# A change to a kernel

A Trainium2 kernel in raw Bass. Each change is traced through the code before it is run; then its result is given, and at the end why.

## The inputs

From the reference program:

~~~python
D_MODEL = 1024
BATCH = 1
SEQ = 512
DEPTH = 1
MEM_LEN = 256
FOX_HEADS = 8
FOX_HEAD_DIM = 64
DSA_HEADS = 8
DSA_HEAD_DIM = 64
IDX_HEADS = 8
IDX_DIM = 64
MEM_HEADS = 4
MEM_HEAD_DIM = 128
BRANCH_WIDTH = 512
N_BRANCHES = 3
D_FF = 2816
ROPE_THETA = 10000.0
Q_BLOCK = 128
TOPK_MAX = 256
EPS = 1e-6
SPLIT_SIZES = (
    BRANCH_WIDTH, BRANCH_WIDTH, BRANCH_WIDTH,
    FOX_HEADS,
    BRANCH_WIDTH, DSA_HEAD_DIM, DSA_HEAD_DIM,
    IDX_HEADS * IDX_DIM, IDX_DIM, IDX_HEADS,
    BRANCH_WIDTH,
    N_BRANCHES * D_MODEL,
)
SPLIT_POINTS = tuple(int(v) for v in np.cumsum(SPLIT_SIZES)[:-1])
D_IN = int(sum(SPLIT_SIZES))
D_MIX = D_MODEL
C_CONV = D_MIX // 2
C_POOL = D_MIX - C_CONV
CONV_HEADS = 8
CONV_WIDTH = 31
POOL_WINDOWS = (2, 4, 8, 16)
N_POOL_GROUPS = len(POOL_WINDOWS)
POOL_GROUP = C_POOL // N_POOL_GROUPS
D_IN_2 = 2 * C_CONV + C_POOL
D_FF_2 = ((8 * D_MODEL // 3 + 255) // 256) * 256
RMS_EPS = 1e-6
LN_EPS = 1e-5
_drawn_inputs = setup_inputs
def setup_inputs(seed=0):
    out = dict(first_inputs(seed))
    for name, value in second_inputs(seed + 1).items():
        if name != "x":
            out[name + "_2"] = value
    return out
def setup_inputs(seed=0):
    import zlib
    import numpy as np
    out = dict(_drawn_inputs(seed))
    spreads = {}
    factors = {'ffn1_norm': 4.72,
     'mix_norm': 4.511,
     'mem_norm': 8.0,
     'fox_q_norm': 8.0,
     'fox_k_norm': 8.0,
     'dsa_q_norm': 8.0,
     'dsa_k_norm': 8.0,
     'mem_q_norm': 8.0,
     'mem_k_norm': 8.0,
     'ffn2_norm': 6.614,
     'b_in_2': 38.186,
     'b_dw_2': 20.163,
     'ln_g_2': 84.683,
     'ln_b_2': 200.0,
     'g_mix_2': 8.0,
     's_pool_2': 8.0,
     'g_ffn_2': 8.0}
    for name, (base, spread) in spreads.items():
        noise = np.random.default_rng([zlib.crc32(name.encode()), seed]).standard_normal(out[name].shape)
        drawn = base * np.exp(spread * noise) if base else spread * noise
        out[name] = __import__('jax').numpy.asarray(drawn.astype(out[name].dtype))
    for name, factor in factors.items():
        out[name] = (out[name] * factor).astype(out[name].dtype)
    return out
~~~

## The kernel

This version passes the check below. Parts that the changes do not touch are left out, as marked.

~~~python
from contextlib import ExitStack
import numpy as np
import concourse.bass as bass
from concourse import mybir
ALU = mybir.AluOpType
ACT = mybir.ActivationFunctionType
F32 = mybir.dt.float32
F32R = mybir.dt.float32r
BF16 = mybir.dt.bfloat16
I32 = mybir.dt.int32
P = 128
D = 1024
S = 512
MEM = 256
DK = D // P
BW = 512
BK = BW // P
HEADS = 8
HD = 64
MHEADS = 4
FF = 2816
FC = FF // P
QB = S // P
# ... lines 24 to 27 left out
EPS = 1e-6
# ... lines 29 to 35 left out
RING = 4
LEAD = 2
FIRST = ((0, slice(0, 2 * P)), (0, slice(2 * P, 4 * P)), (1, slice(0, 4 * P)), (0, slice(4 * P, 8 * P)),
# ... lines 39 to 56 left out
U_DN3 = U_GU3 + N_GU
UNITS = U_DN3 + N_DN
STACK = 4
BLOCK = P // STACK
STACKED = (1, 2, 3)
CONV_BLOCKS = len(STACKED) * STACK
# ... lines 63 to 69 stand in the diff
    VEC_COLS[_name] = (sum(n for _, n in VEC_COLS.values()), _n)
NV = sum(n for _, n in VEC_COLS.values())
IN2_STEPS = ["a", "s"] * 4 + ["p"] * 4
WINDOW_OF = (3, 2, 1, 0)
# ... lines 74 to 77 left out
ITEMS = ([("idx", h, q, (q + 1) * P) for q in range(1, QB) for h in range(HEADS)]
         + [("fox", 2 * c + i, q, (q + 1) * P) for c in range(HEADS // 2) for q in range(QB) for i in range(2)]
# ... lines 80 to 102 left out
def build(nc, T):
    ctx = ExitStack()
    with ctx:
        base = [16512]
        def at(name, shape, dt, offset=None):
            size = int(np.prod(shape[1:])) * 4
            if offset is None:
                offset = base[0]
                base[0] += size + (-size) % 32
            return nc.alloc_sbuf_tensor_at(name, shape, dt, offset=offset)
        raw_at = base[0]
        raw = at("raw_weights", [P, RING, DK * P], F32)
        wl = at("weights_low", [P, RING, DK * P], F32R, raw_at)
        wh = at("weights_high", [P, RING, DK * P], F32R)
        h = at("residual", [P, DK, S], F32)
        x_at = base[0]
# ... lines 119 to 122 left out
        hh = at("hidden_high", [P, FC, S], F32R, big)
        hl = at("hidden_low", [P, FC, S], F32R, big + FC * S * 4)
# ... lines 125 to 156 left out
        ident = at("identity", [P, P], F32)
        ones = at("ones", [P, P], F32)
        bd = at("ones_by_head", [P, P], F32)
        cmask = at("causal_mask", [P, S], F32)
        rstd = at("token_factor", [P, S], F32)
        sig = at("glu_gate", [P, 2, S], F32, base[0])
        cos = at("rope_cos", [P, S], F32)
        sin = at("rope_sin", [P, S], F32)
# ... lines 165 to 171 stand in the diff
        forget = at("log_forget", [P, 2, QB, HEADS], F32)
# ... lines 173 to 178 stand in the diff
        mask_h = at("causal_mask_half", [P, P], BF16, big + 28 * K2 + 1536)
        assert base[0] <= 229368, base[0]
        def v(name, c=0):
            o = VEC_COLS[name][0] + c
            return vec[:, o:o + 1]
# ... lines 184 to 192 left out
        mem_rstd = at("mem_token_factor", [P, MEM], F32, big + 41 * K2)
        sq_high = [at(f"square_high{i}", [P, S], F32R, big + (42 + i) * K2) for i in range(2)]
        sq_low = [at(f"square_low{i}", [P, S], F32R, t_at + (3 + i) * K2) for i in range(2)]
        bd_r = at("ones_by_head_rounded", [P, P], F32R, big + 27 * K2 + 1024)
# ... lines 197 to 203 stand in the diff
        def sem(name):
            if name not in sems:
                sems[name] = ctx.enter_context(nc.semaphore(name))
            return sems[name]
        raw_loaded = [sem(f"raw_loaded{i}") for i in range(RING)]
        high_done, low_done, unit_done = sem("high_done"), sem("low_done"), sem("unit_done")
        t_in, sq_in, halves = [tiles[i] for i in (0, 1, 2, 5)], tiles[3:5], tiles[6:8]
        soft, probs_t, cum = [*tiles[2:5], tiles[8]], tiles[5:7], tiles[8]
        fbias = [tiles[0], tiles[1], cos, sin]
        score_banks = bank[2:5]
        proj, proj2 = [bank[1], bank[0], bank[7]], [bank[0], bank[1], bank[7]]
        pooled = tiles[4:8]
        ln_sq = [tiles[0][:, :], tiles[1][:, :], tiles[2][:, :], tiles[3][:, :]]
        tap_sums, conv_bank, maps = {0: bank[2], 1: bank[4]}, bank[6], [bank[5], bank[4]]
# ... lines 218 to 225 stand in the diff
            return fed(name, m) - DK
        def squares(name):
            return INPUTS.index(name) * (POOL_SQUARES - 1) + (DK - 1) * (name != "mix")
        def totalled(name):
            return DK - 1 + INPUTS.index(name) * (DK - POOL_SQUARES)
        def nth(name):
            return NORMS.index(name) + 1
# ... lines 233 to 252 left out
        for c in range(8):
            SPLITS.setdefault(LAST_READ[c] + 1, []).append(c)
        for c in range(8, 12):
            end = max(p for p in range(IDX_PAIRS, PAIRS) if chunk_id(2 * p) == c) + WEIGH_LAG
# ... lines 257 to 265 stand in the diff
        def gate_unit(g):
            return U_IN + len(IN_STEPS) + g
        def gates_at(n):
            return [g for g in range(GATES) if GATE_STEP[g] + 1 == n]
# ... lines 270 to 275 left out
        def _(sp):
            def first_x(m):
                sp.dma_start(h[:, m, :], T["x_t"][:, m, :]).then_inc(sem(f"x_loaded{m}"), 16)
            def constant(dst, src):
                sp.dma_start(dst[:, :], T[src]).then_inc(sem("constants_loaded"), 16)
            def first_weights(part):
                u, cols = FIRST[part]
# ... lines 283 to 294 left out
            sp.dma_start(raw[:, 2, :], T["weights"][2]).then_inc(raw_loaded[2], 16)
            sp.dma_start(vec[:, DK:], T["vectors"][:, DK:]).then_inc(sem("vectors_loaded"), 16)
            constant(ident, "identity")
            constant(ones, "ones")
            sp.dma_start(raw[:, 3, :], T["weights"][3]).then_inc(raw_loaded[3], 16)
            constant(bd, "ones_by_head")
            constant(cmask, "causal_mask")
            sp.dma_start(pos[:, :], T["positions"]).then_inc(sem("positions_loaded"), 16)
            def weights(first, end):
                with sp.Fori(first, end) as i:
                    for s in range(RING):
                        sp.wait_ge(unit_done, i * RING + (s - RING + 1))
                        sp.dma_start(raw[:, s, :], T["weights"][bass.ds(i * RING + s, 1)].rearrange("a p n -> p (a n)")
                                     ).then_inc(raw_loaded[s], 16)
            weights(1, U_IN2 // RING)
            for u in range(U_IN2 // RING * RING, U_WO2 // RING * RING + 2 * RING):
                sp.wait_ge(unit_done, u - RING + 1)
                sp.dma_start(raw[:, u % RING, :], T["weights"][u]).then_inc(raw_loaded[u % RING], 16)
                for c in STACKED:
                    if u == U_IN2 + 2 * c + 6:
                        sp.wait_ge(sem("glu_done"), c + 1)
                        for b in range(STACK // 2):
# ... lines 317 to 329 stand in the diff
                pool.wait_ge(high_done, u + 1 if i is None else i * RING + (u + 1))
                pool.tensor_tensor(wl[:, u % RING, :], raw[:, u % RING, :], wh[:, u % RING, :].bitcast(F32),
                                   ALU.subtract).then_inc(low_done, 1)
            def low_parts(first, end):
                start, stop = -(-first // RING), end // RING
                for u in range(first, start * RING):
                    low_part(u)
                with pool.Fori(start, stop) as i:
                    for s in range(RING):
# ... lines 339 to 342 left out
            def add_square(total, square):
                pool.tensor_tensor(total, total, square, ALU.add).then_inc(sem("squares_added"), 1)
                added_up[0] += 1
                pool.wait_ge(sem("squares_added"), added_up[0])
            def add_squares(name):
                for m in range(1, POOL_SQUARES):
                    pool.wait_ge(sem("input_square"), fed(name, m))
                    add_square(tiles[0][:, :], tiles[m][:, :])
            pool.wait_ge(sem("first_low"), len(FIRST) + DVE_LOWS - 2)
            pool.sem_inc(low_done, DVE_LOWS)
            pool.wait_ge(sem("squares_totalled"), DK - 1)
            low_parts(DVE_LOWS, U_IN + 2)
            add_squares("mix")
            pool.wait_ge(sem("squares_totalled"), totalled("mix"))
# ... lines 357 to 368 left out
            for g in range(GATES):
# ... lines 370 to 374 left out
                pool.tensor_tensor(gate_slot(g), gate_slot(g), rstd[:, :], ALU.mult).then_inc(sem("gates_scaled"), 1)
# ... lines 376 to 380 left out
            def conv_total(first, c):
                pool.tensor_tensor(tiles[8][:, :], first, conv[:, c, :], ALU.add).then_inc(sem("conv_totalled"), 1)
# ... lines 383 to 386 left out
            conv_total(tiles[8][:, :], 2)
            low_part(U_IN2 + 11)
            pool.wait_ge(sem("conv_done"), 2)
            conv_total(tiles[8][:, :], 3)
# ... lines 391 to 401 stand in the diff
                w = slice(k * P, (k + 1) * P)
                pe.matmul(out, wh[:, u % RING, w], rh, start=start, stop=False)
                pe.matmul(out, wl[:, u % RING, w], rh, start=False, stop=False)
                return pe.matmul(out, wh[:, u % RING, w], rl, start=False, stop=stop)
            def project(u, out, rh, rl, low_at, n=S, inside=None, behind=None, low=low_done):
                pe.wait_ge(low, low_at)
                for k in range(DK):
                    mm = products(out, u, k, rh[:, k, 0:n], rl[:, k, 0:n], k == 0, k == DK - 1)
                    if k == DK - 1:
                        mm.then_inc(unit_done, 1)
                    if k == behind:
                        inside()
            def spread_unit(u, rh, rl, low_at, first=(), held=(None,)):
                pe.wait_ge(low_done, low_at)
# ... lines 416 to 419 left out
                mm.then_inc(unit_done, 1)
            def spread_last(name, u, first, second):
                pe.wait_ge(low_done, u + 2)
                for m in range(DK):
                    mm = products(bank[m][:, :], u, m, *first, False, False)
                    if m == DK - 1:
                        mm.then_inc(unit_done, 1)
                    mm = products(bank[m][:, :], u + 1, m, *second, False, True)
                    mm.then_inc(sem(f"{name}_gathered") if m < DK - 1 else unit_done, 1)
            def pair_start(name, u0, out0, out1):
                for k in range(DK + 3):
                    for unit, out, c in ((u0, out0, k), (u0 + 1, out1, k - 3)):
                        if not 0 <= c < DK:
                            continue
                        if name != "ffn1":
                            if c == 0:
                                pe.wait_ge(low_done, unit + 1)
# ... lines 437 to 440 left out
                        if unit == u0:
                            pe.wait_ge(sem("input_low"), fed(name, c))
                            if c == 0 and name != "ffn1":
                                pe.wait_ge(sem("residual_added"), added(name, 1))
                        mm = products(out, unit, c, xh[:, c, :], xl[:, c, :], c == 0, c == DK - 1)
                        if c == DK - 1:
                            mm.then_inc(unit_done, 1)
                if name != "ffn1":
                    sums(name)
            def sums(name):
                if name == "ffn1":
                    pe.wait_ge(sem("constants_loaded"), 16 * 4)
                pe.wait_ge(sem("squares_totalled"), totalled(name))
# ... lines 454 to 456 left out
                mm.then_inc(sem("norm_sum"), 1)
            def spread_factor(name):
                pe.wait_ge(sem("norm_inverse"), nth(name))
                for b in range(QB):
                    mm = pe.matmul(bank[5][:, b * P:(b + 1) * P], root[:, 1, b:b + 1].to_broadcast([P, P]),
                                   ident[:, :], start=True, stop=True)
                mm.then_inc(sem("norm_spread"), 1)
            def gate_up(name, feed, u0):
                pair_start(feed, u0, bank[0][:, :], bank[1][:, :])
                if feed == "ffn1":
                    project(u0 + 2, bank[2][:, :], xh, xl, len(FIRST) + 1, inside=lambda: sums(feed), behind=DK - 1,
                            low=sem("first_low"))
                    project(u0 + 3, bank[3][:, :], xh, xl, len(FIRST) + 2, inside=lambda: spread_factor(feed), behind=2,
                            low=sem("first_low"))
# ... lines 471 to 478 left out
            def down(name, feed, u0):
                pe.wait_ge(sem(f"{feed}_factor"), 1)
                pe.wait_ge(sem(f"{name}_split"), 3)
                for f in range(2):
                    spread_unit(u0 + f, hh[:, f, :], hl[:, f, :], u0 + f + 1, first=(4, 5, 6, 7, 0, 1, 2, 3) if f == 0 else (), held=(0, f"{name}_banks", FC))
                pe.wait_ge(sem(f"{name}_split"), FC)
                with pe.Fori(0, (FC - 6) // 4) as i:
                    for c in range(4):
                        f = bass.ds(i * 4 + (c + 2), 1)
                        spread_unit(u0 + 2 + c, hh[:, f, :].rearrange("p a n -> p (a n)"),
                                    hl[:, f, :].rearrange("p a n -> p (a n)"), i * 4 + (u0 + c + 3))
                pe.wait_ge(sem(f"{name}_split"), FC + 1)
                for f in range(FC - 4, FC - 2):
                    spread_unit(u0 + f, hh[:, f, :], hl[:, f, :], u0 + f + 1)
                spread_last(name, u0 + FC - 2, (hh[:, FC - 2, :], hl[:, FC - 2, :]), (hh[:, FC - 1, :], hl[:, FC - 1, :]))
# ... lines 494 to 549 left out
                        pe.wait_ge(sem("squares_added"), squares("mix") + DK - 1)
# ... lines 551 to 553 left out
                        mm.then_inc(sem("norm_sum"), 1)
# ... lines 555 to 559 left out
                        mm.then_inc(sem("norm_spread"), 1)
# ... lines 561 to 600 left out
            def scores(p):
                kind, _, _, ext = ITEMS[2 * p]
# ... lines 603 to 607 left out
                parts = 1 if kind == "mem" or ext == P else 2
                size = ext // parts
                for part in range(parts):
                    for n in (2 * p, 2 * p + 1):
                        left, right = score_operands(n)
                        cols = slice(part * size, part * size + size)
                        last = part == parts - 1
# ... lines 615 to 705 left out
            for f in range(N_WO - 2):
                pe.wait_ge(sem("merged_low"), f + 1)
                spread_unit(U_WO + f, mgh[:, f, :], mgl[:, f, :], U_WO + f + 1,
                            first=(6, 7, 0, 1, 2, 3, 4, 5) if f == 0 else (), held=(3, "branches_read", DK))
# ... lines 710 to 739 left out
            def ln_sums():
                pe.wait_ge(sem("conv_totalled"), 3)
                pe.wait_ge(sem("in2_taken"), len(IN2_STEPS) - 2)
                pe.matmul(bank[0][:, :], ones[:, :], tiles[8][:, :], start=True, stop=True).then_inc(sem("ln_summed"), 1)
            def pool_half(first, end):
                for b in range(first, end):
                    u, (k, m) = U_WO2 + b // DK, POOL_HALF[b]
                    if b % DK == 0:
                        pe.wait_ge(low_done, u + 1)
# ... lines 749 to 755 left out
                    if b % DK == DK - 1:
                        mm.then_inc(unit_done, 1)
# ... lines 758 to 778 left out
            mm.then_inc(sem("norm_sum"), 1)
            pool_half(DK, DK + 5)
            pe.wait_ge(sem("norm_inverse"), nth("ln"))
            for b in range(QB):
                mm = pe.matmul(bank[0][:, b * P:(b + 1) * P], root[:, 1, b:b + 1].to_broadcast([P, P]),
                               ident[:, :], start=True, stop=True)
            mm.then_inc(sem("norm_spread"), 1)
            pool_half(DK + 5, 4 * DK)
            for c in range(2):
                pe.wait_ge(sem("mixed_low"), 4 + c + 1)
                spread_unit(U_WO2 + 4 + c, wo2_high[:, c, :], wo2_low[:, c, :], U_WO2 + 4 + c + 1)
# ... lines 790 to 820 stand in the diff
                wait, trip = (lambda c: c) if i is None else (lambda c: i * 4 + c), u // RING + 1
                act.wait_ge(raw_loaded[u % RING], 16 * trip if i is None else i * 16 + 16 * trip)
                if u >= RING or i is not None:
                    act.wait_ge(unit_done, wait(u - RING + 1))
                act.copy(wh[:, u % RING, :], raw[:, u % RING, :]).then_inc(high_done, 1)
            def after(u, i=None):
                if u + LEAD < UNITS:
                    high(u + LEAD, i=i)
            def feed_high(gain, m):
                act.activation(xh[:, m, :], h[:, m, :], ACT.Copy, scale=v(gain, m)).then_inc(sem("input_high"), 1)
# ... lines 831 to 838 stand in the diff
                act.activation(root[:, 0, 0:n], src[:, 0:n], ACT.Sqrt, bias=eps[:, bias:bias + 1], scale=1.0 / count
                               ).then_inc(sem("norm_root"), 1)
            def feed(name, gain, u_last):
                for m in range(DK):
                    act.wait_ge(sem("residual_added"), added(name, m))
                    feed_chunk(name, gain, m)
                    if m == 1:
                        after(u_last)
            def take_gates(n, cast=True):
                for g in gates_at(n):
                    if cast:
                        after(gate_unit(g))
                    act.wait_ge(unit_done, gate_unit(g) + 1)
                    act.copy(gate_slot(g), bank[g % 2][:, :]).then_inc(sem("gates_out"), 1)
            def stepped():
                n_steps = len(IN_STEPS)
                for j in range(n_steps + FLUSH):
# ... lines 856 to 873 left out
                    if 0 <= i < n_steps and IN_STEPS[i] in NORM:
# ... lines 875 to 877 left out
                        act.activation(norm_banks[k % 2][:, 0:n], norm_banks[k % 2][:, 0:n], ACT.Sqrt, bias=eps[:, 0:1],
                                       scale=float(heads(kind)) / P).then_inc(sem("in_rooted"), 1)
                    if j == FORGET_STEP:
# ... lines 881 to 883 left out
                        act.activation(forget[:, 1], forget[:, 1], ACT.Exp, scale=-1.0).then_inc(sem("act_own"), 1)
# ... lines 885 to 899 left out
                    if 0 <= i < n_steps and IN_STEPS[i] in ROPE:
# ... lines 901 to 906 left out
                        half = HD // 2
# ... lines 908 to 911 left out
                    if j == FORGET_STEP + 8:
                        act.wait_ge(sem("forget_out"), 1)
                        act.dma_start(T["forget_sums"], cum[0:HEADS, :]).then_inc(sem("forget_stored"), 16)
# ... lines 915 to 946 left out
            def down(u0, loads=(), between=None):
                for f in range(2):
                    after(u0 + f)
                if between:
                    between()
                with act.Fori(0, (FC - 6) // 4) as i:
                    for c in range(4):
                        after(u0 + 2 + c, i)
                for f in range(FC - 4, FC - 2):
                    after(u0 + f)
                for dst, src, name in loads:
                    act.dma_start(dst, T[src]).then_inc(sem(name), 16)
                after(u0 + FC - 2)
# ... lines 960 to 962 left out
            for m in range(DK):
                if m in FIRST_AT:
                    part = FIRST_AT.index(m)
                    u, cols = FIRST[part]
# ... lines 967 to 986 left out
            def bias(hd):
# ... lines 988 to 1002 left out
            for p in range(LAST):
# ... lines 1004 to 1006 left out
                for n in (2 * p, 2 * p + 1):
# ... lines 1008 to 1014 left out
                    elif n < len(ITEMS):
# ... lines 1016 to 1021 left out
                        act.activation(soft[n % 4][:, 0:ext], soft[n % 4][:, 0:ext], ACT.Exp, scale=-1.0,
                                       bias=stat[:, 0, c:c + 1], accum_out=stat[:, 1, c:c + 1]).then_inc(sem("exped"), 1)
# ... lines 1024 to 1035 left out
                for c in SPLITS.get(p, ()):
# ... lines 1037 to 1039 left out
                    elif c == DK - 1:
                        act.wait_ge(unit_done, U_BR)
                    else:
                        act.wait_ge(sem("out_split"), 8)
                    act.copy(chunk_parts(c)[0], chunk_home(c)).then_inc(sem("out_high"), 1)
# ... lines 1045 to 1056 left out
            for u in range(U_BR, U_BR + N_BR):
                if u >= U_BR + 2:
                    after(u)
                for m in range(DK):
                    if U_BR + (12 * m + 11) // DK == u:
                        act.wait_ge(sem("merge_summed"), m + 1)
                        act.copy(mgh[:, m, :], tiles[3 + m % 2][:, :]).then_inc(sem("merged_high"), 1)
# ... lines 1064 to 1085 left out
            def map_high(i):
                g = WINDOW_OF[i]
                act.wait_ge(sem("pool_out"), i + 1)
                act.copy(wo2_high[:, 4 + g, :], ymix_pool[:, g, :]).then_inc(sem("mixed_high"), 1)
# ... lines 1090 to 1092 left out
            for j, kind in enumerate(IN2_STEPS):
# ... lines 1094 to 1105 left out
                if kind == "p":
                    act.wait_ge(sem("in2_taken"), j + 1)
                    act.activation(pool_in[:, c, PADW:], pool_in[:, c, PADW:], ACT.Identity,
                                   bias=v("b_in_2", 8 + WINDOW_OF[c])).then_inc(sem("pool_biased"), 1)
# ... lines 1110 to 1114 left out
            for c in range(4):
                act.wait_ge(sem("centred"), c + 1)
                act.activation(ln_sq[c], conv[:, c, :], ACT.Square).then_inc(sem("ln_square"), 1)
# ... lines 1118 to 1122 left out
            for c in range(4):
                act.wait_ge(sem("ln_scaled"), c + 1)
                act.activation(ymix[:, c, :], ymix[:, c, :], ACT.Silu, bias=v("ln_b_2", c)).then_inc(sem("ln_out"), 1)
                act.wait_ge(sem("ln_out"), c + 1)
                act.copy(wo2_high[:, c, :], ymix[:, c, :]).then_inc(sem("mixed_high"), 1)
                if c in (0, 2):
                    after(U_WO2 + 2 + c // 2)
            for u in range(U_WO2 + 4, U_GU3 - 1):
# ... lines 1131 to 1148 stand in the diff
            def own(ins):
                owned[0] += 1
                ins.then_inc(sem("dve_own"), 1)
                dve.wait_ge(sem("dve_own"), owned[0])
            def low(name, gain, m):
                dve.wait_ge(sem("input_high"), fed(name, m))
                dve.scalar_tensor_tensor(out=xl[:, m, :], in0=h[:, m, :], scalar=v(gain, m),
                                         in1=xh[:, m, :].bitcast(F32), op0=ALU.mult, op1=ALU.subtract
                                         ).then_inc(sem("input_low"), 1)
            def inverse(name, n=QB):
                dve.wait_ge(sem("norm_root"), nth(name))
                dve.reciprocal(root[:, 1, 0:n], root[:, 0, 0:n]).then_inc(sem("norm_inverse"), 1)
            def total_squares(name):
                for i, m in enumerate((*range(POOL_SQUARES + 1, DK), 0)):
                    if m:
                        dve.wait_ge(sem("input_square"), fed(name, m))
                    else:
                        dve.wait_ge(sem("squares_added"), squares(name))
                    total = tiles[POOL_SQUARES] if m else tiles[0]
                    dve.tensor_tensor(total[:, :], tiles[POOL_SQUARES][:, :], tiles[m][:, :], ALU.add
                                      ).then_inc(sem("squares_totalled"), 1)
                    dve.wait_ge(sem("squares_totalled"), totalled(name) - (DK - POOL_SQUARES) + i + 1)
            def total_first_squares():
                for m in range(1, DK):
                    dve.wait_ge(sem("input_square"), fed("ffn1", m))
# ... lines 1174 to 1176 left out
                    dve.tensor_tensor(tiles[0][:, :], tiles[0][:, :], tiles[m][:, :], ALU.add
                                      ).then_inc(sem("squares_totalled"), 1)
                    dve.wait_ge(sem("squares_totalled"), m)
            def factor(name):
                if name == "ffn1":
                    total_first_squares()
                else:
                    total_squares(name)
                inverse(name)
# ... lines 1186 to 1193 stand in the diff
                        dve.wait_ge(unit_done, u_last + 1)
# ... lines 1195 to 1204 stand in the diff
                    for c in range(2):
                        one = i * 2 + (c + 1)
                        dve.wait_ge(unit_done, i * 4 + (u0 + 2 * c + 1))
                        dve.tensor_tensor(tiles[c][:, :], bank[2 * c][:, :], rstd[:, :], ALU.mult
                                          ).then_inc(sem(f"{name}_gate"), 1)
                        dve.wait_ge(unit_done, i * 4 + (u0 + 2 * c + 2))
                        dve.wait_ge(sem(f"{name}_split"), one)
                        dve.tensor_tensor(tiles[2 + c][:, :], bank[2 * c + 1][:, :], rstd[:, :], ALU.mult
# ... lines 1213 to 1222 left out
            def stepped():
                n_steps = len(IN_STEPS)
                for j in range(n_steps + FLUSH):
                    if j - MEM_STEP == 12:
                        inverse("mem", MEM // P)
                    if j < n_steps:
# ... lines 1229 to 1234 left out
                        dve.wait_ge(unit_done, U_IN + j + 1)
# ... lines 1236 to 1239 left out
                    if 0 <= i < n_steps and IN_STEPS[i] in TURN:
# ... lines 1241 to 1249 left out
                        else:
                            for b in range(QB):
                                ins = dve.tensor_tensor(forget[:, 0, b, :], src[:, b, 0:HEADS],
# ... lines 1253 to 1258 left out
                    if 0 <= i < n_steps and IN_STEPS[i] in NORM:
# ... lines 1260 to 1263 left out
                        gain = ({"f": "fox_", "d": "dsa_", "m": "mem_", "k": "mem_"}[kind[0]]
# ... lines 1265 to 1271 left out
                    if i >= 0 and IN_STEPS[i] in ROPE:
# ... lines 1273 to 1279 left out
                        dve.tensor_tensor(out, t, halves[k % 2][0:m, :], ALU.add).then_inc(sem("in_roped"), 1)
# ... lines 1281 to 1287 left out
                    if 0 <= i < n_steps and IN_STEPS[i] in NORM:
# ... lines 1289 to 1291 left out
                        dve.reciprocal(root_k, root_k).then_inc(sem("in_inverse"), 1)
# ... lines 1293 to 1303 left out
                        dve.wait_ge(sem("norm_spread"), nth("mem"))
# ... lines 1305 to 1327 left out
            dve.wait_ge(sem("constants_loaded"), 16 * 4)
# ... lines 1329 to 1343 left out
            for to in range(0, P, HD):
                half = slice(to, to + HD // 2)
# ... lines 1346 to 1360 left out
            def shift(n):
                kind, hd, q, ext = ITEMS[n]
                s, c = n - N_IDX, n % 4
                if kind == "fox":
                    add = fbias[hd % 4][:, 0:ext]
                    dve.wait_ge(sem(f"bias_loaded{hd % 4}"), 16 * (hd // 4 + 1))
                elif kind == "dsa":
                    add = kept(q) if q else cmask[:, S - P:S]
                else:
                    add = cmask[:, 0:ext]
# ... lines 1371 to 1413 left out
            for m in range(DK):
# ... lines 1415 to 1419 left out
                for n in range(3):
                    ins = dve.tensor_tensor(tiles[n][:, :], bank[3 * (m % 2) + n][:, :], gate_slot(n * DK + m),
# ... lines 1422 to 1469 left out
            def taps():
                for c, count in DVE_TAPS.items():
                    for k in range(count):
# ... lines 1473 to 1475 left out
                        else:
                            ins = dve.scalar_tensor_tensor(out=conv[:, c, :] if k == count - 1 else total, in0=src,
# ... lines 1478 to 1483 left out
            def merge():
                dve.wait_ge(sem("taps_summed"), 2)
                dve.wait_ge(sem("taps_gathered"), 1)
                dve.tensor_tensor(conv[:, 1, :], conv[:, 1, :], conv_bank[:, :], ALU.add).then_inc(sem("taps_merged"), 1)
# ... lines 1488 to 1493 left out
            for j, kind in enumerate(IN2_STEPS):
                c = chunk_of(IN2_STEPS, j)
                out = {"a": tiles[c % 2][:, :], "s": sig[:, c % 2, :], "p": pool_in[:, c, PADW:]}[kind]
                dve.wait_ge(unit_done, U_IN2 + j + 1)
                dve.tensor_tensor(out, proj2[j % 3][:, :], rstd[:, :], ALU.mult).then_inc(sem("in2_taken"), 1)
                if kind == "s":
# ... lines 1500 to 1504 left out
                    dve.scalar_tensor_tensor(out=glu[:, c, TAPS - 1:], in0=tiles[c % 2][:, :],
                                             scalar=v("b_in_2", c), in1=sig[:, c % 2, :],
                                             op0=ALU.add, op1=ALU.mult).then_inc(sem("glu_done"), 1)
# ... lines 1508 to 1521 left out
            def add_ln_square(c):
                dve.wait_ge(sem("ln_square"), c + 1)
                dve.tensor_tensor(ln_sq[0], ln_sq[0], ln_sq[c], ALU.add).then_inc(sem("ln_squares_added"), 1)
# ... lines 1525 to 1535 left out
            dve.wait_ge(sem("norm_spread"), nth("ln"))
            for c in range(4):
                dve.wait_ge(sem("centred"), c + 1)
                dve.scalar_tensor_tensor(out=ymix[:, c, :], in0=conv[:, c, :], scalar=v("ln_g_2", c),
                                         in1=bank[0][:, :], op0=ALU.mult, op1=ALU.mult
                                         ).then_inc(sem("ln_scaled"), 1)
            for c in range(4):
                dve.wait_ge(sem("mixed_high"), 4 + c + 1)
                dve.tensor_tensor(wo2_low[:, c, :], ymix[:, c, :], wo2_high[:, c, :].bitcast(F32), ALU.subtract
                                  ).then_inc(sem("mixed_low"), 1)
# ... lines 1546 to 1568 stand in the diff
def row_units(w):
    return w.reshape(-1, P, D)
def gate_up_units(gate, up):
    g, u = column_units(gate), column_units(up)
    return np.stack([g, u], axis=1).reshape(-1, P, DK * P)
def mixed_units(w):
    b = w.reshape(DK, P, DK, P).transpose(0, 2, 1, 3)
    pools = np.stack([b[k, m] for k, m in POOL_HALF]).reshape(4, DK, P, P).transpose(0, 2, 1, 3)
    return np.concatenate([pools.reshape(4, P, DK * P), row_units(w[:BW])])
def in_units(w, w_mem):
# ... lines 1579 to 1581 left out
    cols = {"ik": np.concatenate([ik, ff, iw, pad], axis=1), "dk": np.concatenate([dk, dv], axis=1),
# ... lines 1583 to 1593 left out
def by_chunk(x):
    return np.ascontiguousarray(x.T.reshape(DK, P, -1).transpose(1, 0, 2))
def vectors(a):
    out = np.zeros((P, NV), np.float32)
    def put(name, cols):
        o, n = VEC_COLS[name]
# ... lines 1600 to 1606 stand in the diff
        put(name, a[name][0][:, None])
    put("b_forget", np.broadcast_to(a["b_forget"][0], (P, HEADS)))
    for name in ("b_in_2", "b_dw_2", "ln_g_2", "ln_b_2", "s_pool_2"):
        put(name, a[name][0].reshape(-1, P).T)
    taps = np.concatenate([np.zeros((1, BW), np.float32), a["w_dw_2"][0]])
    put("w_dw_2", a["w_dw_2"][0].reshape(TAPS, 4, P)[:, :2].transpose(2, 1, 0).reshape(P, 2 * TAPS))
    taps = taps[:, P:]
    put("w_taps_2", taps.reshape(TAP_GROUPS, STACK, CONV_BLOCKS, BLOCK).transpose(1, 3, 2, 0).reshape(P, -1))
    put("inv_freq", np.tile(inverse_frequencies(), 4)[:, None])
# ... lines 1616 to 1620 left out
def constants():
    i = np.arange(P)
    ident = np.eye(P, dtype=np.float32)
# ... lines 1624 to 1630 left out
def kernel(**inputs):
# ... lines 1632 to 1634 left out
    stream = np.concatenate([
# ... lines 1636 to 1639 left out
        gate_up_units(a["w_gate_2"][0], a["w_up_2"][0]), row_units(a["w_down_2"][0]),
    ])
    arrays = {
        "weights": np.ascontiguousarray(stream),
# ... lines 1644 to 1649 stand in the diff
    }
# ... lines 1651 to 1659 stand in the diff
~~~

## The check

Each version is built for the chip and then run in the instruction-level simulator with its race detector on. The run must end, and the outputs must be finite and agree with the reference within bounds. A version can fail by a data race, a semaphore race, a deadlock, NaN or inf, wrong values, a read of memory that it has not written, or a refusal by the build. The simulator fills memory that was never written with NaN and refuses most reads of bytes that still belong to an earlier tile.

## Change 1, to the kernel above

~~~diff
--- before.py
+++ after.py
@@ -63,7 +63,7 @@
 TAP_GROUPS = (TAPS + STACK) // STACK
 VEC_COLS = {}
 for _name, _n in (("ffn1_norm", 8), ("mix_norm", 8), ("mem_norm", 8), ("ffn2_norm", 8), ("g_mix_2", 8),
-                  ("g_ffn_2", 8), ("g_final_2", 8), ("fox_q_norm", 1), ("fox_k_norm", 1), ("dsa_q_norm", 1),
+                  ("g_ffn_2", 8), ("fox_q_norm", 1), ("fox_k_norm", 1), ("dsa_q_norm", 1),
                   ("dsa_k_norm", 1), ("mem_q_norm", 1), ("mem_k_norm", 1), ("b_forget", HEADS), ("b_in_2", 12),
                   ("w_dw_2", 2 * TAPS), ("w_taps_2", CONV_BLOCKS * TAP_GROUPS), ("b_dw_2", 4), ("ln_g_2", 4), ("ln_b_2", 4), ("s_pool_2", 4),
                   ("inv_freq", 1), ("pool_inv", len(WINDOWS) * PADW)):
@@ -165,7 +165,9 @@
         psum_a = at("pool_sum_a", [P, PADW + S], F32, base[0])
         km = at("mem_k", [P, 4, MEM], F32)
         psum_b = at("pool_sum_b", [P, PADW + S], F32, base[0])
+        gain_at = base[0]
         vm = at("mem_v", [P, MEM // P, BW], F32)
+        gain_row = at("final_gain_row", [P, D], F32, gain_at)
         ident_stack = at("identity_stacked", [P, BLOCK], F32)
         iw = at("idx_weights", [P, QB, HEADS], F32)
         eps = at("epsilons", [P, 4], F32)
@@ -173,6 +175,7 @@
         mx8 = at("top8", [P, 8], F32)
         stat = at("softmax_stats", [P, 3, 4], F32)
         root = at("token_root", [P, 2, QB], F32)
+        last_stat = at("last_stats", [P, 5, QB], F32)
         t_at = base[0]
         tiles = [at(f"tile{i}", [P, S], F32) for i in range(9)]
         ident_h = at("identity_half", [P, P], BF16)
@@ -197,7 +200,7 @@
         ones_r = at("ones_rounded", [P, P], F32R, big + 27 * K2 + 1536)
         pos = at("positions_in", [P, S], I32, t_at + 8 * K2)
         ang, turns, turns_raw = tiles[4:7]
-        out_t = at("out_t", [P, DK, S], F32, x_at)
+        out_rows = at("out_rows", [P, QB, D], F32, x_at)
         sel_at = [None, 0, 2 * P, 5 * P]
         bank = [ctx.enter_context(nc.psum_tensor(f"bank{i}", [P, S], F32)) for i in range(8)]
         sems = {}
@@ -218,8 +221,8 @@
         NORM = ("fq", "fk", "dk", "dq", "mq", "km")
         ROPE = ("iq", "ik", "dq", "dk")
         TURN = ("fv", "vm", "ik", "dk")
-        INPUTS = ("ffn1", "mix", "ffn2", "mix2", "ffn3", "final")
-        NORMS = ("ffn1", "mix", "mem", "ffn2", "mix2", "ln", "ffn3", "final")
+        INPUTS = ("ffn1", "mix", "ffn2", "mix2", "ffn3")
+        NORMS = ("ffn1", "mix", "mem", "ffn2", "mix2", "ln", "ffn3")
         def fed(name, m):
             return INPUTS.index(name) * DK + m + 1
         def added(name, m):
@@ -257,9 +260,7 @@
             SPLITS.setdefault(max(end, LAST_READ[DK - 1] + 2), []).append(c)
         LAST = max(SPLITS) + 1
         POOL_SQUARES = 5
-        POOL_OUT = 2
-        STORES = (2, 3, 4, 5, 0, 6, 7, 1)
-        FINAL_ADDS = 1
+        HALVES = D // BW
         MEM_STEP = 0
         SEARCH0 = HEADS // 2
         FORGET_STEP = 9
@@ -317,13 +318,12 @@
                             for s in range(STACK):
                                 sp.dma_start(stacked_part(c, b, s), glu_part(c, b)).then_inc(sem(f"stacked_low{c}"), 16)
             weights(U_WO2 // RING + 2, UNITS // RING)
-            for m in STORES:
-                if m < POOL_OUT:
-                    sp.wait_ge(sem("pool_out_ready"), m + 1)
-                else:
-                    sp.wait_ge(sem("out_ready"), m - POOL_OUT + 1)
-                sp.dma_start(T["out_t"][:, m, :], out_t[:, m, :]).then_inc(sem("out_stored"), 16)
-            sp.wait_ge(sem("out_stored"), 16 * DK)
+            for b in range(QB):
+                sp.wait_ge(sem("left_rows_ready"), b + 1)
+                sp.dma_start(T["out"][:, b, 0:BW], out_rows[:, b, 0:BW]).then_inc(sem("out_stored"), 16)
+                sp.wait_ge(sem("right_rows_ready"), b + 1)
+                sp.dma_start(T["out"][:, b, BW:D], out_rows[:, b, BW:D]).then_inc(sem("out_stored"), 16)
+            sp.wait_ge(sem("out_stored"), 16 * QB * HALVES)
         @block.gpsimd
         def _(pool):
             def low_part(u, i=None):
@@ -391,11 +391,6 @@
             low_parts(U_IN2 + 12, U_GU3 + 2)
             add_squares("ffn3")
             low_parts(U_GU3 + 2, UNITS)
-            add_squares("final")
-            pool.wait_ge(sem("out_factor"), 1)
-            for m in range(POOL_OUT):
-                pool.wait_ge(sem("out_gained"), m + 1)
-                pool.tensor_tensor(out_t[:, m, :], out_t[:, m, :], rstd[:, :], ALU.mult).then_inc(sem("pool_out_ready"), 1)
         @block.tensor
         def _(pe):
             def products(out, u, k, rh, rl, start, stop):
@@ -790,31 +785,43 @@
             pe.wait_ge(sem("mixed_low"), DK)
             spread_last("wo2", U_WO2 + 6, (wo2_high[:, 2, :], wo2_low[:, 2, :]), (wo2_high[:, 3, :], wo2_low[:, 3, :]))
             gate_up("g3", "ffn3", U_GU3)
-            down("g3", "ffn3", U_DN3)
-            pe.wait_ge(sem("residual_added"), added("final", 4))
-            def last_sums(square, first, last):
-                for b in range(QB):
-                    mm = pe.matmul(bank[4][:, b:b + 1], square[:, b * P:(b + 1) * P], ones[:, 0:1],
-                                   start=(first and b == 0), stop=(last and b == QB - 1), skip_group_check=True)
-                return mm
-            def keep_warm(n):
-                for _ in range(n):
-                    pe.matmul(bank[0][:, :], wh[:, (UNITS - 1) % RING, 0:P], hh[:, FC - 1, :], start=True, stop=True)
-            pe.wait_ge(sem("residual_added"), added("final", 0))
-            keep_warm(3)
-            pe.wait_ge(sem("squares_totalled"), totalled("ffn3") + FINAL_ADDS)
-            last_sums(tiles[0], True, False)
-            pe.wait_ge(sem("input_square"), fed("final", DK - 2))
-            last_sums(tiles[DK - 2], False, False)
-            pe.wait_ge(sem("input_square"), fed("final", DK - 1))
-            last_sums(tiles[DK - 1], False, True).then_inc(sem("norm_sum"), 1)
-            keep_warm(3)
-            pe.wait_ge(sem("residual_added"), added("final", 6))
-            spread_factor("final")
-            for b in range(QB):
-                mm = pe.matmul(bank[6][:, b * P:(b + 1) * P], root[:, 1, b:b + 1].to_broadcast([P, P]),
-                               ident[:, :], start=True, stop=True)
-            mm.then_inc(sem("spread_again"), 1)
+            def residual_rows(a):
+                b, half = a // HALVES, a % HALVES
+                for m in range(BK):
+                    pe.matmul(bank[a][:, m * P:(m + 1) * P], h[:, half * BK + m, b * P:(b + 1) * P], ident[:, :],
+                              is_transpose=True, start=(m == 0), stop=False, skip_group_check=True)
+            def row_products(a, f, stop):
+                tok, cols, u = slice(a // HALVES * P, (a // HALVES + 1) * P), slice(a % HALVES * BW, (a % HALVES + 1) * BW), U_DN3 + f
+                pe.matmul(bank[a][:, :], hh[:, f, tok], wh[:, u % RING, cols], start=False, stop=False,
+                          skip_group_check=True)
+                pe.matmul(bank[a][:, :], hl[:, f, tok], wh[:, u % RING, cols], start=False, stop=False,
+                          skip_group_check=True)
+                return pe.matmul(bank[a][:, :], hh[:, f, tok], wl[:, u % RING, cols], start=False, stop=stop,
+                                 skip_group_check=True)
+            def down_rows():
+                pe.wait_ge(sem("ffn3_factor"), 1)
+                pe.wait_ge(sem("residual_added"), (len(INPUTS) - 1) * DK)
+                pe.wait_ge(sem("g3_split"), 3)
+                for f in range(FC - 2):
+                    if f == 2:
+                        pe.wait_ge(sem("g3_split"), FC)
+                    if f == FC - 4:
+                        pe.wait_ge(sem("g3_split"), FC + 1)
+                    pe.wait_ge(low_done, U_DN3 + f + 1)
+                    for a in (4, 5, 6, 7, 0, 1, 2, 3):
+                        if f == 0:
+                            if a == 0:
+                                pe.wait_ge(sem("g3_banks"), FC)
+                            residual_rows(a)
+                        mm = row_products(a, f, False)
+                    mm.then_inc(unit_done, 1)
+                pe.wait_ge(low_done, UNITS)
+                for a in range(QB * HALVES):
+                    mm = row_products(a, FC - 2, False)
+                    if a == QB * HALVES - 1:
+                        mm.then_inc(unit_done, 1)
+                    row_products(a, FC - 1, True).then_inc(sem("rows_gathered"), 1)
+            down_rows()
         @block.scalar
         def _(act):
             def high(u, i=None):
@@ -831,8 +838,7 @@
             def feed_square(m):
                 act.activation(tiles[m][:, :], h[:, m, :], ACT.Square).then_inc(sem("input_square"), 1)
             def feed_chunk(name, gain, m):
-                if gain:
-                    feed_high(gain, m)
+                feed_high(gain, m)
                 feed_square(m)
             def feed_root(name, src, n=QB, count=D, bias=0):
                 act.wait_ge(sem("norm_sum"), nth(name))
@@ -1131,18 +1137,21 @@
                 after(u)
             feed("ffn3", "g_ffn_2", U_GU3 - 1)
             gate_up("g3", "ffn3", U_GU3)
-            down(U_DN3)
+            down(U_DN3, ((gain_row[:, :], "final_gain_rows", "constants_loaded"),))
             act.activation(root[:, 0, 0:1], eps[:, 0:1], ACT.Sqrt).then_inc(sem("act_own"), 1)
             act.wait_ge(sem("act_own"), 4)
-            for m in range(DK):
-                act.wait_ge(sem("residual_added"), added("final", m))
-                feed_chunk("final", None, m)
-                if m < POOL_OUT:
-                    act.activation(out_t[:, m, :], h[:, m, :], ACT.Copy, scale=v("g_final_2", m)
-                                   ).then_inc(sem("out_gained"), 1)
-            feed_root("final", bank[4])
-            act.wait_ge(sem("spread_again"), 1)
-            act.copy(rstd[:, :], bank[6][:, :]).then_inc(sem("out_factor"), 1)
+            for b in range(QB):
+                for half in range(HALVES):
+                    act.wait_ge(sem("rows_gathered"), b * HALVES + half + 1)
+                    act.activation(tiles[half][:, :], bank[b * HALVES + half][:, :], ACT.Square,
+                                   accum_out=last_stat[:, half, b:b + 1]).then_inc(sem("rows_squared"), 1)
+                act.wait_ge(sem("rows_squared"), (b + 1) * HALVES)
+                act.wait_ge(sem("rows_factor"), 2 * b + 1)
+                act.activation(last_stat[:, 3, b:b + 1], last_stat[:, 1, b:b + 1], ACT.Sqrt, scale=1.0 / D,
+                               bias=last_stat[:, 2, b:b + 1]).then_inc(sem("norm_root"), 1)
+                act.wait_ge(sem("rows_factor"), 2 * b + 2)
+                act.activation(out_rows[:, b, 0:BW], out_rows[:, b, 0:BW], ACT.Copy, scale=last_stat[:, 4, b:b + 1]
+                               ).then_inc(sem("left_rows_ready"), 1)
         @block.vector
         def _(dve):
             owned = [0]
@@ -1186,8 +1195,8 @@
                 dve.wait_ge(sem("norm_spread"), nth(name))
                 dve.tensor_copy(rstd[:, :], bank[5][:, :]).then_inc(sem(f"{name}_factor"), 1)
                 dve.wait_ge(sem(f"{name}_factor"), 1)
-            def feed(name, gain, gathered, u_last, share, parts=True, count=DK):
-                for m in range(count):
+            def feed(name, gain, gathered, u_last, share):
+                for m in range(DK):
                     if m < DK - 1:
                         dve.wait_ge(sem(f"{gathered}_gathered"), m + 1)
                     else:
@@ -1195,10 +1204,9 @@
                     dve.scalar_tensor_tensor(out=h[:, m, :], in0=bank[m][:, :], scalar=share,
                                              in1=h[:, m, :], op0=ALU.mult, op1=ALU.add
                                              ).then_inc(sem("residual_added"), 1)
-                    if parts and m:
+                    if m:
                         low(name, gain, m - 1)
-                if parts:
-                    low(name, gain, DK - 1)
+                low(name, gain, DK - 1)
             def gate_up(name, u0):
                 dve.sem_inc(sem(f"{name}_split"), 1)
                 with dve.Fori(0, FC // 2) as i:
@@ -1546,23 +1554,18 @@
             feed("ffn3", "g_ffn_2", "wo2", U_GU3 - 1, 1.0)
             factor("ffn3")
             gate_up("g3", U_GU3)
-            def last_residual():
-                dve.wait_ge(unit_done, UNITS)
-                dve.scalar_tensor_tensor(out=h[:, DK - 1, :], in0=bank[DK - 1][:, :], scalar=1.0,
-                                         in1=h[:, DK - 1, :], op0=ALU.mult, op1=ALU.add
-                                         ).then_inc(sem("residual_added"), 1)
-            feed("final", None, "g3", UNITS - 1, 1.0, parts=False, count=DK - 1)
-            dve.wait_ge(sem("input_square"), fed("final", POOL_SQUARES))
-            dve.wait_ge(sem("squares_added"), squares("final"))
-            dve.tensor_tensor(tiles[0][:, :], tiles[0][:, :], tiles[POOL_SQUARES][:, :], ALU.add
-                              ).then_inc(sem("squares_totalled"), 1)
-            last_residual()
-            inverse("final")
-            dve.wait_ge(sem("norm_spread"), nth("final"))
-            for m in range(POOL_OUT, DK):
-                dve.scalar_tensor_tensor(out=out_t[:, m, :], in0=h[:, m, :], scalar=v("g_final_2", m),
-                                         in1=bank[5][:, :], op0=ALU.mult, op1=ALU.mult
-                                         ).then_inc(sem("out_ready"), 1)
+            dve.wait_ge(sem("constants_loaded"), 16 * 5)
+            for b in range(QB):
+                dve.wait_ge(sem("rows_squared"), b * HALVES + 1)
+                dve.tensor_scalar(last_stat[:, 2, b:b + 1], last_stat[:, 0, b:b + 1], 1.0 / D, EPS, ALU.mult, ALU.add
+                                  ).then_inc(sem("rows_factor"), 1)
+                own(dve.tensor_tensor(out_rows[:, b, 0:BW], bank[b * HALVES][:, :], gain_row[:, 0:BW], ALU.mult))
+                dve.wait_ge(sem("norm_root"), len(NORMS) + b + 1)
+                dve.reciprocal(last_stat[:, 4, b:b + 1], last_stat[:, 3, b:b + 1]).then_inc(sem("rows_factor"), 1)
+                dve.wait_ge(sem("rows_factor"), 2 * b + 2)
+                dve.scalar_tensor_tensor(out=out_rows[:, b, BW:D], in0=bank[b * HALVES + 1][:, :],
+                                         scalar=last_stat[:, 4, b:b + 1], in1=gain_row[:, BW:D],
+                                         op0=ALU.mult, op1=ALU.mult).then_inc(sem("right_rows_ready"), 1)
 def column_units(w):
     n = w.shape[1] // P
     return w.reshape(DK, P, n, P).transpose(2, 1, 0, 3).reshape(n, P, DK * P)
@@ -1600,7 +1603,6 @@
         out[:, o:o + n] = cols
     for name in ("ffn1_norm", "mix_norm", "mem_norm", "ffn2_norm", "g_mix_2", "g_ffn_2"):
         put(name, a[name][0].reshape(-1, P).T)
-    put("g_final_2", a["g_final_2"].reshape(-1, P).T)
     for name in ("fox_q_norm", "fox_k_norm", "dsa_q_norm", "dsa_k_norm"):
         put(name, np.tile(a[name][0], 2)[:, None])
     for name in ("mem_q_norm", "mem_k_norm"):
@@ -1644,6 +1646,7 @@
         "x_t": by_chunk(a["x"][0]),
         "mem_t": by_chunk(a["mem"][0]),
         "positions": np.ascontiguousarray(np.broadcast_to(a["positions"], (P, S))),
+        "final_gain": np.ascontiguousarray(a["g_final_2"].reshape(1, D)),
         "pool_weights": np.ascontiguousarray(a["w_pool_2"][0].transpose(1, 0, 2)),
         "vectors": vectors(a),
         **constants(),
@@ -1651,9 +1654,10 @@
     nc = bacc.Bacc("TRN2", target_bir_lowering=False, num_devices=1)
     T = {n: nc.dram_tensor(n, x.shape, mybir.dt.from_np(x.dtype), kind="ExternalInput").ap()
          for n, x in arrays.items()}
-    T["out_t"] = nc.dram_tensor("out_t", (P, DK, S), F32, kind="ExternalOutput").ap()
+    T["out"] = nc.dram_tensor("out", (P, QB, D), F32, kind="ExternalOutput").ap()
+    T["final_gain_rows"] = T["final_gain"][0, :].partition_broadcast(P)
     T["forget_sums"] = nc.dram_tensor("forget_sums", (HEADS, S), F32, kind="Internal").ap()
     build(nc, T)
     r = run(nc, [arrays], core_ids=[0])
-    got = r.results[0]["out_t"]
-    return np.ascontiguousarray(got.transpose(2, 1, 0).reshape(1, S, D))
+    got = r.results[0]["out"]
+    return np.ascontiguousarray(got.transpose(1, 0, 2).reshape(1, S, D))
~~~

### Trace

1. The hunks in order.
- VEC_COLS loses `g_final_2` (8 columns).
- `gain_row` [P, 1024] is laid at `gain_at`, the offset of `vm`. `last_stat` [P, 5, 4] is new.
- `out_t` becomes `out_rows` [P, 4, 1024] at `x_at`.
- INPUTS and NORMS lose "final". `HALVES` = 2 replaces POOL_OUT, STORES and FINAL_ADDS.
- SP stores half rows on `left_rows_ready` and `right_rows_ready`.
- Pool loses its final sums and multiplies.
- PE's last down becomes `down_rows`: tokens on partitions, all eight banks, `rows_gathered`.
- ACT loads `gain_row`, then squares, roots and scales per token block.
- DVE drops the last residual add and gains a block loop.
- The host adds `final_gain` and reads `out`.

2. Sizes. `vm` is 2 × 512 × 4 = 4096 bytes and `gain_row` is 1024 × 4 = 4096, so `ident_stack` behind it is untouched. `out_rows` is 4 × 1024 × 4 = 16384, the size of the old `out_t` (8 × 512 × 4). `last_stat` takes 80 bytes, padded to 96, and `vec` shrinks by 32 bytes before padding. The total cannot be formed because allocation lines are left out; growth is under 100 bytes.

3. Does the new product compute the same thing? `row_units` makes unit f the rows 128f to 128f+127 of the down weight, [P, 1024]. In `row_products`, `hh[:, f, tok]` is stationary (K = hidden, M = 128 tokens) and `wh[:, u % RING, cols]` is moving (N = 512). A matmul is `lhsT.T @ rhs`, so the result is tokens × model columns. The products are hh·wh, hl·wh and hh·wl, the same three as in `products`. For a = 5: tokens 256 to 383, columns 512 to 1023, bank 5. The output is 512 fp32, one bank exactly. Shapes and values agree.

4. Does the residual survive in PSUM? `residual_rows(a)` issues four fp32 transposes of `h` into columns m·128, with `start=(m == 0)`. The first clears the bits of the bank and sets its 128 columns. Transposes 1 to 3 find clear bits and overwrite. The Trainium skill's PSUM page says an fp32 transpose sets the bits on its outputs; only 1- and 2-byte transposes never accumulate. Every later product has `start=False`, and all 512 columns then have set bits, so it adds. For a = 5 the chunks are 4 to 7 and token block 2, matching columns 512 to 1023. No other group touches the bank in between. Input and output are both F32 and `ident` is F32.

5. Is `h` finished when PE reads it? `pe.wait_ge(sem("residual_added"), (len(INPUTS) - 1) * DK)` waits for 32. Mix, ffn2, mix2 and ffn3 give 8 increments each, so 32 is the last one of ffn3. DVE writes `h` no more, since the removed feed was the only later writer. Closed.

6. Are the banks free? At f = 0 banks 4 to 7 come first. Bank 5 held the spread factor, and the `ffn3_factor` wait follows DVE's copy out of it. The wo2 sums in 4 to 7 were read before residual_added reached 32. Banks 0 to 3 sit behind `g3_banks` ≥ FC, as in the old `held`. Split waits are 3 before f = 0, FC before f = 2 and FC + 1 before f = 18, the old points.

7. Does the weight ring still turn? Each f from 0 to 19 increments `unit_done` once, and f = 20 increments it at a = 7. Unit 21 never does, so the total stops at UNITS − 1. Who waits for UNITS? Only `last_residual` and the final DVE feed did, both removed. ACT's `high` for UNITS − 1 needs UNITS − 4, and so does SP. Pool's `low_parts(U_GU3 + 2, UNITS)` stays, so `low_done` reaches UNITS. In the last loop PE holds slots of units 20 and 21, and nothing reloads them. No cycle appears.

8. `gain_row`: who else owns those bytes? `vm` served memory attention, and `psum_b` the pooling of the second mixer. ACT issues the load after `after(u0 + FC - 3)`, whose `high` waits on `unit_done` values from down units. PE got there past `mixed_low` ≥ DK, which follows the pooled maps. Old readers are therefore ordered ahead. The source is one row broadcast over 128 partitions, and a DMA source may repeat. DVE waits for `constants_loaded` ≥ 80. Printed increments are four `constant` calls (64) and this load (16), and the earlier waits at 64 are all met before the fifth. An increment in a left-out line cannot be excluded, but none is printed.

9. Block loop, b = 0. PE raises `rows_gathered` to 1 after bank 0's last product. ACT squares bank 0 into `tiles[0]` with the sum in `last_stat[:, 0, 0]`; rows_squared = 1. DVE waits for 1, writes `last_stat[:, 2]` = sum/1024 + EPS, rows_factor = 1, then reads bank 0. Could DVE and ACT meet in bank 0? ACT's read has completed at rows_squared 1, and ACT goes on to bank 1. ACT waits for rows_squared 2 (its own accumulator) and rows_factor 1, then takes Sqrt(sum₁/1024 + bias), which is the full mean plus EPS. norm_root goes 7 to 8, and DVE waits for `len(NORMS) + 0 + 1` = 8. The reciprocal makes rows_factor 2; both engines wait for 2. DVE reads bank 1 after ACT's square of it has finished. ACT moves on to bank 2.

10. b = 1: rows_squared waits are 3 and 4, rows_factor 3 and 4, norm_root 9. b = 3: rows_squared 7 and 8, rows_factor 7 and 8, norm_root 11. Each counter has one incrementing engine, and ACT's b + 1 begins after it waited for rows_factor 2b + 2. The write-after-write on `tiles[half]` across blocks lies behind ACT's rows_squared wait.

11. `out_rows` left half: DVE writes it inside `own`, which waits for completion before the reciprocal is issued. ACT scales it in place after rows_factor 2b + 2, so the order is carried. `ACT.Copy` with a [P, 1] scale is the form `feed_high` uses. SP stores left on `left_rows_ready` b + 1 and right on `right_rows_ready` b + 1, 8 stores, final wait 128. The bytes at `x_at` were last read in the g3 gate-up products, which precede rows_gathered.

12. `tiles[0]` and `tiles[1]`: DVE used them in the g3 gate loop. PE waited for g3_split FC + 1 before rows_gathered, so ACT's overwrite follows. Pool's ffn3 sums there were totalled before the ffn3 factor. The removed Pool block took no wait that a survivor needs.

13. Host: `out[p, b, d]` is token 128b + p, and `transpose(1, 0, 2)` restores the order. No printed reader of `g_final_2` columns remains.

14. Forecast: no fault follows from the printed lines. The riskiest new access is the accumulation of products onto the transposed residual, closed by `start=(m == 0)` with fp32 bits set. Next is the gain load over `vm`, whose old readers are ordered ahead by ACT's `unit_done` waits (step 8), while DVE's reads of `gain_row` are closed by the wait at 16 * 5. The version should pass, with doubt left for unseen aliases and the builder's view of the transposes.

Verdict before the run: it passes the check (chance of passing: 77 in 100).

### Result

The version passed the check.

## Why change 1 passed

A near version failed with a data race:

~~~text
PsumBankConflict: PSUM bank conflict (core 0): Activation READ(bank0) and the earlier DVE READ(bank0) both use PSUM bank 0, partitions 0-31, and nothing orders them: the earlier instruction is DVE instruction #1074 and engine Activation is only synchronized with DVE instructions through #1073.
Prior Instruction I-10402 : DVE TensorTensor wait:S[rows_gathered]>=1 out=[dt.float32@out_rows_131_set:[[4096, 128], [1, 512]]] in=[dt.float32@bank0_set:[[512, 128], [1, 512]], dt.float32@final_gain_row_100_set:[[1024, 128], [1, 512]]] op=AluOpType.mult  update:S[dve_own]++1
[cut]
~~~

From that version to this one:

~~~diff
--- before.py
+++ after.py
@@ -1557,16 +1557,14 @@
             dve.wait_ge(sem("constants_loaded"), 16 * 5)
             for b in range(QB):
-                dve.wait_ge(sem("rows_gathered"), b * HALVES + 1)
-                own(dve.tensor_tensor(out_rows[:, b, 0:BW], bank[b * HALVES][:, :], gain_row[:, 0:BW], ALU.mult))
                 dve.wait_ge(sem("rows_squared"), b * HALVES + 1)
                 dve.tensor_scalar(last_stat[:, 2, b:b + 1], last_stat[:, 0, b:b + 1], 1.0 / D, EPS, ALU.mult, ALU.add
                                   ).then_inc(sem("rows_factor"), 1)
-                dve.wait_ge(sem("rows_gathered"), (b + 1) * HALVES)
-                own(dve.tensor_tensor(out_rows[:, b, BW:D], bank[b * HALVES + 1][:, :], gain_row[:, BW:D], ALU.mult))
+                own(dve.tensor_tensor(out_rows[:, b, 0:BW], bank[b * HALVES][:, :], gain_row[:, 0:BW], ALU.mult))
                 dve.wait_ge(sem("norm_root"), len(NORMS) + b + 1)
                 dve.reciprocal(last_stat[:, 4, b:b + 1], last_stat[:, 3, b:b + 1]).then_inc(sem("rows_factor"), 1)
                 dve.wait_ge(sem("rows_factor"), 2 * b + 2)
-                dve.tensor_scalar(out_rows[:, b, BW:D], out_rows[:, b, BW:D], last_stat[:, 4, b:b + 1], None, ALU.mult
-                                  ).then_inc(sem("right_rows_ready"), 1)
+                dve.scalar_tensor_tensor(out=out_rows[:, b, BW:D], in0=bank[b * HALVES + 1][:, :],
+                                         scalar=last_stat[:, 4, b:b + 1], in1=gain_row[:, BW:D],
+                                         op0=ALU.mult, op1=ALU.mult).then_inc(sem("right_rows_ready"), 1)
 def column_units(w):
     n = w.shape[1] // P
~~~

The place most easily broken is the per-block epilogue, where two engines read each PSUM bank: ACT squares `bank[b * HALVES + half]`, and DVE multiplies the same bank by `gain_row`.

The deciding rule is in the message, and the Trainium skill's PSUM page agrees: two different engines may not be in one bank and quadrant at once, even when both only read.

In the near version DVE's multiply waited only for `rows_gathered` ≥ `b * HALVES + 1`, the count that also releases ACT's Square. With b = 0, I-10402 (`wait:S[rows_gathered]>=1`) and an Activation read of bank0, likely the Square, had nothing between them.

This version puts `dve.wait_ge(sem("rows_squared"), b * HALVES + 1)` ahead of the multiply, and the Square raises that semaphore on completion.

The odd bank had the same gap, with a wait on `(b + 1) * HALVES`. Here its only DVE read follows `norm_root` ≥ `len(NORMS) + b + 1`, which ACT raises after waiting for `rows_squared` ≥ `(b + 1) * HALVES`. The near run stopped at bank0, so the odd-bank conflict is not run.

On a chip. No chip run of this version is shown, and a pass in the simulator leaves that open.

The trace in hindsight. Step 9 decided it: it asked whether DVE and ACT could meet in bank 0 and closed that with rows_squared, then closed bank 1. Step 14 named the residual accumulation as riskiest instead; the near version's fault was the bank reads.

Step 7 is false in "Only `last_residual` and the final DVE feed did": the old feed had `count=DK - 1`, so m ran 0 to 6 and its `unit_done` branch was not reached. Only `last_residual` waited for UNITS, so the conclusion stands. Step 5 is false in "the removed feed was the only later writer": that feed wrote chunks 0 to 6 of `h`, and the removed `last_residual` wrote `h[:, DK - 1, :]`. Both are gone, so that conclusion stands too.

Steps 2, 6, 8 and 12 leaned on left-out lines (space total, bank readers, aliases of `vm`). The pass settles those doubts, and the builder's acceptance of the fp32 transposes, for the simulator.

To carry over. When an epilogue makes two engines read the same PSUM bank, check that the second waits on the first reader's completion, since a shared wait on the matmul's semaphore releases both at once.
